# A change to a kernel

A Trainium2 kernel in raw Bass. Each change is traced through the code before it is run; then its result is given, and at the end why.

## The inputs

From the reference program:

~~~python
D_MODEL = 1024
BATCH = 1
SEQ = 256
DEPTH = 2
DEC_BATCH = 8
DEC_SEQ = 4
PAST_LEN = 2048
PAGE_SIZE = 128
N_MIXERS = 2
N_CONV_LAYERS = (DEPTH + N_MIXERS - 1) // N_MIXERS
N_RET_LAYERS = DEPTH // N_MIXERS
CONV_DIM = D_MODEL
CONV_WIDTH = 3
RET_HEADS = 4
RET_DK = D_MODEL // RET_HEADS
RET_DV = 2 * RET_DK
RET_CHUNK = 128
ROPE_BASE = 10000.0
N_MEM = 256
XA_HEADS = 4
XA_DIM = D_MODEL // XA_HEADS
XA_WIDTH = XA_HEADS * XA_DIM
N_GROUPS = 4
EXPERTS_PER_GROUP = 8
N_EXPERTS = N_GROUPS * EXPERTS_PER_GROUP
TOP_K_IN_GROUP = 2
EXPERT_FF = 256
EPS = 1e-6
CONV_MIX_W = 3 * CONV_DIM
CONV_IN = CONV_MIX_W + XA_WIDTH
CONV_OUT_IN = CONV_DIM + XA_WIDTH
RET_MIX_W = 2 * RET_HEADS * RET_DK + 2 * RET_HEADS * RET_DV
RET_IN = RET_MIX_W + XA_WIDTH
RET_OUT_IN = RET_HEADS * RET_DV + XA_WIDTH
kernel_name = 'hybrid_conv_retention_hmoe_step'
_drawn_inputs = setup_inputs
def setup_inputs(seed: int = 0) -> dict:
    key = jax.random.key(seed)
    ks = jax.random.split(key, 24)
    f32 = jnp.float32
    def nrm(k, shape, scale):
        return jax.random.normal(k, shape, f32) * scale
    return {
        'x_prompt': nrm(ks[0], (BATCH, SEQ, D_MODEL), 1.0),
        'x_sample': nrm(ks[1], (DEC_BATCH, DEC_SEQ, D_MODEL), 1.0),
        'state_conv': nrm(ks[2], (N_CONV_LAYERS, DEC_BATCH, CONV_WIDTH - 1, CONV_DIM), 1.0),
        'state_ret': nrm(ks[3], (N_RET_LAYERS, DEC_BATCH, RET_HEADS, RET_DK, RET_DV), 0.25),
        'cache_mem_k': nrm(ks[4], (DEPTH, DEC_BATCH, N_MEM, XA_HEADS, XA_DIM), 1.0),
        'cache_mem_v': nrm(ks[5], (DEPTH, DEC_BATCH, N_MEM, XA_HEADS, XA_DIM), 1.0),
        'mem_prompt': nrm(ks[6], (BATCH, N_MEM, D_MODEL), 1.0),
        'norm_mix': 1.0 + nrm(ks[7], (DEPTH, D_MODEL), 0.02),
        'norm_ffn': 1.0 + nrm(ks[8], (DEPTH, D_MODEL), 0.02),
        'mem_norm': 1.0 + nrm(ks[9], (DEPTH, D_MODEL), 0.02),
        'w_mem_kv': nrm(ks[10], (DEPTH, D_MODEL, 2 * XA_WIDTH), D_MODEL ** -0.5),
        'conv_w_in': nrm(ks[11], (N_CONV_LAYERS, D_MODEL, CONV_IN), D_MODEL ** -0.5),
        'conv_w': nrm(ks[12], (N_CONV_LAYERS, CONV_WIDTH, CONV_DIM), CONV_WIDTH ** -0.5),
        'conv_w_out': nrm(ks[13], (N_CONV_LAYERS, CONV_OUT_IN, D_MODEL), CONV_OUT_IN ** -0.5),
        'ret_w_in': nrm(ks[14], (N_RET_LAYERS, D_MODEL, RET_IN), D_MODEL ** -0.5),
        'ret_gn': 1.0 + nrm(ks[15], (N_RET_LAYERS, RET_HEADS * RET_DV), 0.02),
        'ret_w_out': nrm(ks[16], (N_RET_LAYERS, RET_OUT_IN, D_MODEL), RET_OUT_IN ** -0.5),
        'moe_w_group': nrm(ks[17], (DEPTH, D_MODEL, N_GROUPS), D_MODEL ** -0.5),
        'moe_w_router': nrm(ks[18], (DEPTH, D_MODEL, N_EXPERTS), D_MODEL ** -0.5),
        'moe_w_gate_up': nrm(ks[19], (DEPTH, N_EXPERTS, D_MODEL, 2 * EXPERT_FF), D_MODEL ** -0.5),
        'moe_w_down': nrm(ks[20], (DEPTH, N_EXPERTS, EXPERT_FF, D_MODEL), EXPERT_FF ** -0.5),
        'final_norm': 1.0 + nrm(ks[21], (D_MODEL,), 0.02),
    }
def setup_inputs(seed=0):
    import zlib
    import numpy as np
    out = dict(_drawn_inputs(seed))
    spreads = {}
    factors = {'mem_norm': 2.768, 'ret_gn': 3.099, 'final_norm': 2.752}
    for name, (base, spread) in spreads.items():
        noise = np.random.default_rng([zlib.crc32(name.encode()), seed]).standard_normal(out[name].shape)
        drawn = base * np.exp(spread * noise) if base else spread * noise
        out[name] = __import__('jax').numpy.asarray(drawn.astype(out[name].dtype))
    for name, factor in factors.items():
        out[name] = (out[name] * factor).astype(out[name].dtype)
    return out
~~~

## The kernel

This version passes the check below. Parts that the changes do not touch are left out, as marked.

~~~python
from contextlib import ExitStack
import numpy as np
import concourse.bass as bass
from concourse import mybir
F32 = mybir.dt.float32
I32 = mybir.dt.int32
U32 = mybir.dt.uint32
ALU = mybir.AluOpType
ACT = mybir.ActivationFunctionType
AX = mybir.AxisListType
P = 128
D = 1024
KD = D // P
TP, NB, NS = 256, 8, 4
TD = NB * NS
T = TP + TD
PAST = 2048
NM = 256
H = 4
# ... lines 20 to 24 left out
SLOT = 4096
R = 7
# ... lines 27 to 44 left out
def pack_sequence(l):
    out = []
    for i in range(PACKS):
# ... lines 48 to 50 left out
        if l == 0 and i in MEMORY_IN:
# ... lines 52 to 57 stand in the diff
         + [("kc1", c) for c in range(4)] + [("vc1", c) for c in range(4)] + [("rout", c) for c in range(8)])
# ... lines 59 to 68 left out
HELD_BEFORE = {("dn", (1, 2, 1)): ("gu", (1, 1, 1)), ("gu", (1, 3, 0)): ("gu", (1, 1, 2)),
# ... lines 70 to 76 stand in the diff
            ("decay", H * 2 * P), ("dmask", TD), ("inner", H * NS), ("tail", 2 * H), ("kvm", 2 * H), ("fold", P),
# ... lines 78 to 93 left out
def build(nc, a):
    with ExitStack() as ctx:
# ... lines 96 to 98 left out
        def S(name):
            if name not in sems:
                sems[name] = ctx.enter_context(nc.semaphore(name))
            return sems[name]
        ring = sb("ring", R * SLOT)
# ... lines 104 to 106 left out
        hT_ = sb("hT", KD * T)
        small = sb("small", 64)
        arena = sb("arena", 20992)
        bank = [ctx.enter_context(nc.psum_tensor(f"bank{i}", [P, 512], F32)) for i in range(8)]
        def C(name, rows=P):
            o, w = CC[name]
            return cst[0:rows, o:o + w]
        def G(name):
            o, w = PC[name]
            return par[:, o:o + w]
        def ar(off, n):
            return arena[:, off:off + n]
        def v3(ap, k):
            return ap.rearrange("p (k t) -> p k t", k=k)
        def v4(ap, o, k):
            return ap.rearrange("p (o k n) -> p o k n", o=o, k=k)
        HM1, KTO, VO, SQO, CATO, PHO, QMO = 0, 2048, 4096, 6144, 8448, 15360, 18688
        xT, hT = v3(xT_[:, :], KD), v3(hT_[:, :], KD)
        hm1 = v3(ar(HM1, KD * NM), KD)
        KT = v3(ar(KTO, 2048), 8)
        V = v3(ar(VO, 2048), 2)
        sq = v3(ar(SQO, KD * T), KD)
        cat = v3(ar(CATO, 24 * T), 24)
# ... lines 130 to 132 left out
        qx = v3(ar(PHO, 8 * T), 8)
# ... lines 134 to 136 left out
        half_t = T // 2
        quarter = SLOT // 4
        sums = [v4(ar(o, quarter), 2, 4) for o in (QMO, QMO + quarter, CATO + 8 * T)]
        mixed = [v3(ar(CATO + 16 * T + 2 * T * i, 2 * T), 4) for i in range(4)]
# ... lines 141 to 146 stand in the diff
        cvp = v3(ar(PHO + 2432, 16), 8)
        cvs = v3(ar(PHO + 2448, 128), 8)
# ... lines 149 to 152 left out
        qTh, kTh = v3(ar(PHO, 576), 2), v3(ar(PHO + 576, 576), 2)
        vtok = v3(ar(PHO + 2304, 1024), 2)
        s1, on = v3(ar(HM1, 1024), 2), v3(ar(HM1 + 1024, 1024), 2)
        ktail, ST = v3(ar(SQO, 512), 2), ar(SQO + 512, 384)
        rot = ar(SQO + 896, 288)
        dec = CATO + 16 * T
        early = v3(ar(CATO + 2048, KD * T), KD)
        cosr, sinr = ar(SQO + 1184, T), ar(SQO + 1472, T)
# ... lines 161 to 163 left out
        th = [ar(SQO + 1184 + 288 * i, T) for i in range(2)]
# ... lines 165 to 206 left out
        def slot(s):
# ... lines 208 to 214 stand in the diff
            return {0: (ar(CATO + 2048, half), ar(CATO + 4096, half)),
# ... lines 216 to 239 left out
        def rin_banks(c):
            return [bank[b][:, 0:T] for b in ((0, 1, 2, 3), None, (0, 1, 0, 1))[c % 3]] if c < 13 else \
                [bank[b][:, 0:T] for b in (4, 5, 4, 5)]
        X_BANKS = (0, 1, 5, 6)
# ... lines 244 to 249 stand in the diff
        COLLECTED = {"mem": 0, "mix0": 1, "mix1": 3}
        SUMS = {"mem": 0, "mix0": 1, "mix1": 2, "final": 3}
        NORM_DONE = {"mem": 16, "mix0": 24, "mix1": 32, "final": 40}
        def wait_used(eng, name):
            k, c = name
            if k in ("gu", "dn"):
                l, i, part = c
# ... lines 257 to 263 stand in the diff
                      "st": (f"state_stored{c % 2}", 16 * (c // 2 + 1))}[k]
            eng.wait_ge(S(sem), v)
            if k == "cin":
                eng.wait_ge(S("mixing"), mixed_by("s4", c))
        MIXING = {"c11": 1, "s4": 2, "u3": 3, "c22": 4, "s1": 5, "c21": 6, "s3": 7, "s2": 8, "c12": 9}
        def mixed_by(what, c):
# ... lines 270 to 275 stand in the diff
            return [v3(bank[4 * (c % 2) + n][:, 0:T], 2) for n in range(4)]
        @block.sync
        def _(sp):
# ... lines 279 to 353 left out
            for name in RING:
                for other in LOADED_AHEAD_OF.get(name, ()):
                    load_beside(other)
# ... lines 357 to 362 stand in the diff
                if n == 0:
                    sp.dma_start(slot(0)[:, half:SLOT], src[:, half:SLOT]).then_inc(S("landed0"), 16)
# ... lines 365 to 380 left out
        def _(pe):
# ... lines 382 to 800 left out
            def project_in(name, c, src, drained):
                outs = rin_banks(c) if name == "rin" else [bank[4 * (c % 2) + o][:, 0:T] for o in range(4)]
                w = landed(pe, (name, c)).rearrange("p (o k n) -> p o k n", o=4, k=KD)
                for o in range(4):
                    drained(c, o)
                    for k in range(KD):
                        if src is early and o == 0:
                            pe.wait_ge(S("early"), k + 1)
                        mm = pe.matmul(outs[o], w[:, o, k, :], src[:, k, :],
                                       start=(k == 0), stop=(k == KD - 1))
                    mm.then_inc(S(name + "_sum"), 1)
                    if src is early and o == 1:
                        norm_sum("mix1", T)
# ... lines 814 to 834 left out
            def conv_in(c):
# ... lines 836 to 843 left out
                pe.wait_ge(S("mixing"), mixed_by("s3", c))
                product(third, cin_quarter(c, 2), mixed[2], True)
                pe.wait_ge(S("mixing"), mixed_by("s2", c))
# ... lines 847 to 854 stand in the diff
                pe.wait_ge(S("mixing"), mixed_by("s4", c))
                pe.wait_ge(S("kept"), 3 * c + 2)
# ... lines 857 to 859 left out
# ... lines 860 to 865 stand in the diff
            pe.wait_ge(S("kv1_out"), 8)
            dec_t = slice(TP, T)
            def state_quad(h, n):
# ... lines 869 to 893 stand in the diff
                          skip_group_check=True).then_inc(S("d_fold"), 1)
# ... lines 895 to 913 left out
            def keys_and_scores(h):
# ... lines 915 to 937 left out
                for dt in range(2):
                    for j in range(4):
                        mm = pe.matmul(bank[5][32 * j:32 * j + 32, dt * P:(dt + 1) * P], kTh[:, dt, dec_t],
                                       C("ident"), start=True, stop=True, skip_group_check=True)
# ... lines 942 to 955 stand in the diff
                    pe.wait_ge(S("d_state"), 16 * h)
                for dt in range(2):
                    for c in range(2):
                        mm = pe.matmul(bank[2 + dt][:, :], ktail[:, c, dt * P:(dt + 1) * P], vtok[:, c, :],
                                       start=(c == 0), stop=(c == 1))
                    mm.then_inc(S("r_s1"), 1)
                pe.wait_ge(S("r_st"), h + 1)
                pe.wait_ge(S("kvar_ready"), 2 * h + 2)
                pe.matmul(bank[5][:, :], ST[:, 0:P], vtok[:, 0, :], start=True, stop=True).then_inc(S("r_o"), 1)
                pe.wait_ge(S("r_vdec"), h + 1)
                for c in range(2):
                    mm = pe.matmul(bank[6][:, :], ST[:, (1 + c) * P:(2 + c) * P], vtok[:, c, :],
# ... lines 968 to 973 stand in the diff
                        for j in range(4):
                            b = 4 * f + j
                            pe.matmul(bank[7][32 * j:32 * j + 32, :], qm[:, 2 * h + dt, 32 * b:32 * b + 32],
                                      st[:, j, dt, :], start=(f == 0 and dt == 0), stop=(j > 0 and f == 1 and dt == 1),
                                      skip_group_check=True)
# ... lines 979 to 982 left out
            def turn_outputs(h):
                for c in range(2):
                    pe.wait_ge(S("r_normed"), 2 * h + c + 1)
                    for e in range(4):
# ... lines 987 to 1001 stand in the diff
# ... lines 1002 to 1005 left out
                else:
                    if o == 2:
                        pe.wait_ge(S("r_normed"), 9)
# ... lines 1009 to 1018 stand in the diff
# ... lines 1019 to 1022 left out
        def _(act):
# ... lines 1024 to 1057 left out
            def memory_ahead(*js):
                for j in js:
# ... lines 1060 to 1065 left out
                    dst = KT[:, 2 * j:2 * j + 2, :] if c < 2 else v3(V[:, j % 2, (c - 2) * 512:(c - 1) * 512], 2)
                    act.activation(dst, v3(bank[KV_BANKS[1][j]][:, :], 2), ACT.Copy) \
                       .then_inc(S("kv1_out"), 1)
            def store_memory():
# ... lines 1070 to 1075 stand in the diff
                    act.wait_ge(S(f"state_stored{f}"), 16 * h)
                act.dma_start(a["out_rs"][2 * h + f], slot(AT[("st", 2 * h + f)] % R)) \
                    .then_inc(S(f"state_stored{f}"), 16)
            def attention(i):
# ... lines 1080 to 1202 left out
            squares("mix1", xT, T, lambda k: act.wait_ge(S("y_added"), KD * (PACKS - 1) + k + 1))
# ... lines 1204 to 1250 stand in the diff
            store_state(H - 1, 1)
# ... lines 1252 to 1260 left out
        def _(dve):
            def V_(ins):
                chain(dve, "vector_chain", ins)
# ... lines 1264 to 1272 left out
            def norm(name, src, dests, n):
                dve.wait_ge(S("ms_out"), SUMS[name] + 1)
                V_(dve.reciprocal(rstd[:, 0:n], ms[:, 0:n]))
                for dst, gname in dests:
                    for k in range(KD):
                        dve.scalar_tensor_tensor(out=dst[:, k, :], in0=src[:, k, :], scalar=G(gname)[:, k:k + 1],
                                                 in1=rstd[:, 0:n], op0=ALU.mult, op1=ALU.mult) \
                           .then_inc(S("normed"), 1)
            def memory_kv():
                for j in range(4, 8):
# ... lines 1283 to 1289 stand in the diff
# ... lines 1290 to 1306 left out
# ... lines 1307 to 1312 stand in the diff
# ... lines 1313 to 1562 left out
                dve.tensor_tensor(sums[0], cin_quarter(c, 2), cin_quarter(c, 3), ALU.add).then_inc(S("mixing"), 1)
# ... lines 1564 to 1567 left out
                dve.tensor_tensor(sums[1], sums[0], cin_quarter(c, 0), ALU.subtract).then_inc(S("mixing"), 1)
            def outputs(c):
                top, side, third, fifth = cin_banks(c)
                dve.wait_ge(S("cin_sum"), 7 * c + 2)
                dve.wait_ge(S("kept"), 3 * c + 1)
                dve.tensor_tensor(z[:, 0:2, 0:half_t], kept, side, ALU.add).then_inc(S("mixing"), 1)
                if c == 0:
                    dve.wait_ge(S("kv_sum"), 8)
                dve.wait_ge(S("mixing"), mixed_by("s2", c))
                dve.tensor_tensor(sums[2], cin_quarter(c, 1), sums[1], ALU.subtract).then_inc(S("mixing"), 1)
                dve.wait_ge(S("cin_sum"), 7 * c + 4)
# ... lines 1579 to 1588 stand in the diff
                dve.tensor_tensor(z[:, 2:4, 0:half_t], u_sb, side, ALU.add).then_inc(S("mixing"), 1)
# ... lines 1590 to 1608 stand in the diff
                                     z[:, 1, TP:T].rearrange("p (b t) -> p b t", b=NB), ALU.mult))
# ... lines 1610 to 1618 left out
# ... lines 1619 to 1628 stand in the diff
            dve.wait_ge(S("y_added"), KD * PACKS)
            for k in range(KD):
                dve.tensor_scalar(early[:, k, :], xT[:, k, :], G("mix1")[:, k:k + 1], None, ALU.mult) \
# ... lines 1632 to 1637 left out
            dve.tensor_tensor(cosr, C("cos"), rstd, ALU.mult).then_inc(S("turned_cos"), 1)
            dve.tensor_tensor(sinr, C("sin"), rstd, ALU.mult).then_inc(S("turned_cos"), 1)
# ... lines 1640 to 1658 stand in the diff
                                            qTh[:, dt, TP:T].rearrange("p (b s) -> p b s", s=NS),
                                            inner.unsqueeze(1).to_broadcast([P, NB, NS]), ALU.mult)
# ... lines 1661 to 1670 stand in the diff
# ... lines 1671 to 1683 left out
                dve.tensor_tensor(STd[g, :], bank[4][g, 3 * P:3 * P + TD], C("dmask")[g, :], ALU.mult).then_inc(S("r_std"), 1)
                dve.wait_ge(S("r_dec"), h + 1)
# ... lines 1686 to 1697 stand in the diff
                    dst = cat[:, 4 * h:4 * h + 4, q * P:(q + 1) * P]
                    ins = dve.tensor_tensor(dst, dst, v3(bank[5 + q][:, :], 4), ALU.mult)
# ... lines 1700 to 1705 stand in the diff
            dve.wait_ge(S("r_oturn"), 9)
            for e in range(4):
                dst = cat[:, 0:16, TP:T].rearrange("p (h e) t -> p h e t", e=4)[:, :, e, :]
                ins = dve.tensor_tensor(dst, dst, bank[7][:, e * P:(e + 1) * P].rearrange("p (h t) -> p h t", h=H),
                                        ALU.mult)
                if e < 3:
                    V_(ins)
# ... lines 1713 to 1719 stand in the diff
# ... lines 1720 to 1722 left out
        def _(pool):
# ... lines 1724 to 1747 left out
            pool.dma_start(a["out_cvp"], cvp).then_inc(S("mixer_stored"), 16)
            pool.dma_start(a["out_cvs"], cvs).then_inc(S("mixer_stored"), 16)
# ... lines 1750 to 1760 stand in the diff
# ... lines 1761 to 1812 left out
def lay_out(x):
# ... lines 1814 to 1831 left out
    for h in range(H):
# ... lines 1833 to 1838 stand in the diff
    o["kc"] = np.ascontiguousarray(x["cache_mem_k"].reshape(2, 4, 2, NM, 8, P).transpose(0, 1, 5, 2, 4, 3)
# ... lines 1840 to 1877 left out
~~~

## The check

Each version is built for the chip and then run in the instruction-level simulator with its race detector on. The run must end, and the outputs must be finite and agree with the reference within bounds. A version can fail by a data race, a semaphore race, a deadlock, NaN or inf, wrong values, a read of memory that it has not written, or a refusal by the build. The simulator fills memory that was never written with NaN and refuses most reads of bytes that still belong to an earlier tile. The race detector takes semaphore waits and drains, with what follows from them, as order. Queue order serves between TensorE's matmuls and transposes, except in the row-tile case below; on another engine it does not order a compute instruction's write after an earlier compute instruction's read, whatever the distance. It also counts as data races, when nothing orders them, two engines on one PSUM bank and 32-partition quadrant, reads included; two matmuls from different row tiles of one tiling mode into one bank and quadrant; and two Pool instructions in which different Q7 cores both read or both write the same 16 partitions, the cores being counted from each operand's start partition. A wait on an engine's compute instruction covers its earlier compute instructions. Most reads of SBUF or PSUM bytes last written under another tensor's name are refused, padding included.

## Change 1, to the kernel above

~~~diff
--- before.py
+++ after.py
@@ -52,6 +52,8 @@
             out.append(("kv1", MEMORY_IN[i]))
         out += [("dn", (l, i, n)) for n in range(2)]
     return out
+HOLD = 3
+RIN_BLOCKS = (2, 3, 5, 6, 8, 9, 11, 12)
 SEQ_B = ([("rin", 0)]
          + [x for h in range(H) for x in [("rin", 3 * h + c) for c in (1, 2, 3)] + [("st", 2 * h + f) for f in range(2)]]
          + [("rin", 13)]
@@ -70,7 +72,10 @@
                ("dn", (0, 2, 1)): ("gu", (0, 1, 1)), ("dn", (0, 2, 0)): ("gu", (0, 1, 2))}
 SPLIT = ("gu", (1, 2, 0))
 RING = [name for name in SEQ if name not in EXTRA]
+for held in range(HOLD + 1):
+    RING.insert(RING.index(("rin", 0)) + 1 + R * held, ("held", held))
 AT = {name: n for n, name in enumerate(RING)}
+LOADS = {name: sum(1 for m in range(n % R, n + 1, R) if RING[m][0] != "held") for n, name in enumerate(RING)}
 SPILL_AT = {("dn", (l, PACKS - 1, 1)): l for l in range(2)}
 def constant_columns():
     cols = [("ident", P), ("ones", P), ("tri", P), ("cos", T), ("sin", T),
@@ -141,6 +146,12 @@
         z = v3(ar(CATO + 8 * T + quarter, 4 * T), 4)
         kept = v3(ar(PHO + 2752, T), 2)
         u_sb = v3(ar(PHO + 2752 + T, T), 2)
+        held = AT[("held", 0)] % R * SLOT
+        turned_ = [v3(ring[:, held + 2 * T * i:held + 2 * T * i + 2 * T], 4) for i in range(4)]
+        first_w = [v3(ring[:, held + 8 * T + 512 * o:held + 8 * T + 512 * o + 512], 4) for o in range(2)]
+        second_w = [v3(ring[:, held + 8 * T + 1024:held + 8 * T + 1536], 4), v3(ar(SQO + 1760, 512), 4)]
+        zr = v3(ar(PHO, 4 * T), 4)
+        kept_r, u_r, rot2 = v3(ar(PHO + 4 * T, T), 2), v3(ar(PHO + 5 * T, T), 2), ar(PHO + 6 * T, T)
         full = [ar(SQO + 576 + 306 * i, 306) for i in range(2)]
         yc = [ar(SQO + 1188 + 288 * i, T) for i in range(2)]
         stc = v3(ar(PHO + 2304, 128), 8)
@@ -208,7 +219,7 @@
             return ring[:, s * SLOT:(s + 1) * SLOT]
         def landed(eng, name):
             n = AT[name]
-            eng.wait_ge(S(f"landed{n % R}"), 16 * (n // R + 1))
+            eng.wait_ge(S(f"landed{n % R}"), 16 * LOADS[name])
             return slot(n % R)
         def beside(name):
             half, waves = SLOT // 2, CC["cos"][0]
@@ -244,6 +255,7 @@
         SPREAD = ((2, 3, 4), (0, 1, 4))
         JOBS = (0, 1, None, 2, 3, 4, 5, 6, 7)
         DECODE = JOBS.index(None)
+        GATE_ORDER = (2, 3, 0, 1)
         counts = {}
         block = ctx.enter_context(nc.Block())
         NORM = {"mem": 0, "mix0": 1, "ffn0": 2, "mix1": 3, "ffn1": 4, "final": 5}
@@ -257,7 +269,8 @@
                 eng.wait_ge(S("gu_sum" if k == "gu" else "y_sum"), (4 if k == "gu" else 2) * (PACKS * l + i) + part + 1)
                 return
             sem, v = {"kv0": ("kv_sum", 2 * (c + 1)), "kv1": ("kv_sum", 8 + 2 * (c + 1)),
-                      "cin": ("cin_sum", 7 * c + 6), "rin": ("rin_sum", 4 * (c + 1)),
+                      "cin": ("cin_sum", 7 * c + 6), "rin": ("rin_sum", rin_count(c + 1, 0) if k == "rin" else 0),
+                      "held": ("rin_sum", rin_count(RIN_BLOCKS[-1], 7)),
                       "kc0": ("dec_scores", c + 1), "kc1": ("dec_scores", 4 + c + 1),
                       "vc0": ("dec_pv", c + 1), "vc1": ("dec_pv", 4 + c + 1),
                       "cout": ("proj", 2 * (c + 1)), "rout": ("proj", 8 + c + 1),
@@ -270,6 +283,22 @@
             if what in ("s1", "s3", "s2"):
                 return ("s1", "s3", "s2").index(what) + 1 if c == 0 else 3 + 9 * (c - 1) + MIXING[what]
             return 3 + 9 * c + ({"c21": 5, "c12": 6}[what] if c == 7 and what in ("c21", "c12") else MIXING[what])
+        CIN_MIXED, CIN_KEPT = 3 + 9 * 7 + 6, 3 * 8
+        def rin_count(c, p):
+            return sum(7 if d in RIN_BLOCKS else 4 for d in range(c)) + p
+        def rin_mixed(what, c):
+            return CIN_MIXED + 4 + 5 * RIN_BLOCKS.index(c) + ("c11", "u3", "c22", "c21", "c12").index(what) + 1
+        def rin_kept(what, c):
+            return CIN_KEPT + 3 * RIN_BLOCKS.index(c) + ("p1", "u2", "p5").index(what) + 1
+        def rin_summed(what, c):
+            return 5 * RIN_BLOCKS.index(c) + {"s3": 1, "s2": 3, "s1": 4, "s4": 5}[what]
+        def rin_quarter(c, q):
+            w = slot(AT[("rin", c)] % R)[:, q * quarter:(q + 1) * quarter]
+            return [v3(w[:, 512 * o:512 * o + 512], 4) for o in range(2)]
+        def rin_whole(c, q):
+            return slot(AT[("rin", c)] % R)[:, q * quarter:(q + 1) * quarter]
+        def block_banks(c):
+            return [v3(bank[b][:, 0:T], 2) for b in ((0, 1, 7, 4) if c % 3 == 2 else (0, 1, 2, 3))]
         def cin_quarter(c, q):
             return v4(slot(AT[("cin", c)] % R)[:, q * quarter:(q + 1) * quarter], 2, 4)
         def cin_banks(c):
@@ -357,6 +386,8 @@
                 if name == ("gu", (1, 0, 0)):
                     load_first_half()
                 n = AT[name]
+                if name[0] == "held":
+                    continue
                 if n >= R:
                     wait_used(sp, RING[n - R])
                 src = source(name)
@@ -847,8 +878,6 @@
                 pe.wait_ge(S("kept"), 3 * c + 1)
                 product(top, sums[1], mixed[1], False)
                 pe.wait_ge(S("mixing"), mixed_by("s1", c))
-                if c >= 2:
-                    pe.wait_ge(S("kept"), 3 * (c - 2) + 3)
                 product(fifth, sums[0], mixed[0], True)
                 pe.wait_ge(S("mixing"), mixed_by("c11", c))
                 product(side, cin_quarter(c, 3), mixed[3], True)
@@ -860,6 +889,7 @@
             pe.wait_ge(S("mixing"), mixed_by("c12", 6))
             pe.wait_ge(S("qx_out0"), 7)
             attention(0)
+            pe.wait_ge(S("conv_out"), 8)
             project_out(0, 16)
             route(0)
             experts(0)
@@ -869,25 +899,67 @@
                 half, dt = divmod(n, 2)
                 pe.wait_ge(S("kvar_ready"), 2 * h + half + 1)
                 pe.wait_ge(S("r_vdec"), h + 1)
-                if n == 0 and h + 1 < H:
-                    pe.wait_ge(S("roped"), h + 2)
-                elif n == 0:
-                    pe.wait_ge(S("qx_out1"), 1)
+                if n == 0:
+                    pe.wait_ge(S("mixing"), rin_mixed("c12", 3 * h + 3))
                 for j in range(4):
                     if n:
                         pe.wait_ge(S("d_state"), 16 * h + 4 * (n - 1) + j + 1)
                     g = slice(32 * j, 32 * j + 32)
                     pe.matmul(bank[j][:, :], kvar[half][g, dt * P:(dt + 1) * P], vdec[g, :],
                               start=True, stop=True).then_inc(S("d_add"), 1)
-            def query_drained(c, o):
-                h = c // 3
-                if h and o < 2:
-                    pe.wait_ge(S("r_gg"), 4 * (h - 1) + 3 + o)
-                elif h:
-                    pe.wait_ge(S("r_s1out"), 2 * (h - 1) + o - 1)
-                if h and o == 2:
-                    fold_outputs(h - 1)
+            def block_product(out, w, x, first):
+                for o in range(2):
+                    for k in range(4):
+                        mm = pe.matmul(out[:, o, :], w[o][:, k, :], x[:, k, :], start=(first and o == 0 and k == 0),
+                                       stop=(k == 3), skip_group_check=True)
+                mm.then_inc(S("rin_sum"), 1)
+            def block_in(c, begins, between):
+                top, side, third, fifth = block_banks(c)
+                landed(pe, ("rin", c))
+                begins("top")
+                block_product(top, rin_quarter(c, 0), hT[:, 0:4, 0:half_t], True)
+                begins("side")
+                block_product(side, rin_quarter(c, 1), hT[:, 4:8, 0:half_t], True)
+                begins("third")
+                pe.wait_ge(S("mixing"), CIN_MIXED + 4)
+                pe.wait_ge(S("sums"), rin_summed("s3", c))
+                block_product(third, rin_quarter(c, 2), turned_[2], True)
+                pe.wait_ge(S("sums"), rin_summed("s2", c))
+                pe.wait_ge(S("kept"), rin_kept("p1", c))
+                block_product(top, second_w, turned_[1], False)
+                between()
+                begins("fifth")
+                pe.wait_ge(S("sums"), rin_summed("s1", c))
+                block_product(fifth, first_w, turned_[0], True)
+                pe.wait_ge(S("mixing"), rin_mixed("c11", c))
+                block_product(side, rin_quarter(c, 3), turned_[3], True)
+                pe.wait_ge(S("sums"), rin_summed("s4", c))
+                pe.wait_ge(S("kept"), rin_kept("u2", c))
+                block_product(top, rin_quarter(c, 1), hT[:, 4:8, half_t:T], False)
+            def query_begins(h):
+                def begins(what):
+                    if what == "top":
+                        pe.wait_ge(S("mixing"), rin_mixed("c12", 3 * h + 2))
+                    elif what == "side":
+                        pe.wait_ge(S("mixing"), rin_mixed("c21", 3 * h + 2))
+                    else:
+                        pe.wait_ge(S("r_s1out"), 2 * h + (1 if what == "third" else 2))
+                return begins
+            def gate_begins(h):
+                def begins(what):
+                    if what == "top" and h:
+                        pe.wait_ge(S("d_state"), 16 * (h - 1) + 13)
+                    elif what == "side" and h:
+                        pe.wait_ge(S("d_state"), 16 * (h - 1) + 14)
+                    elif what == "third":
+                        pe.wait_ge(S("r_ktail"), 2 * h + 2)
+                    elif what == "fifth":
+                        pe.wait_ge(S("r_st"), h + 1)
+                        pe.wait_ge(S("r_std"), h + 1)
+                return begins
             def fold_outputs(h):
+                pe.wait_ge(S("mixing"), rin_mixed("c22", 3 * h + 2))
+                pe.wait_ge(S("kept"), rin_kept("p5", 3 * h + 2))
                 pe.wait_ge(S("d_ocr"), h + 1)
                 pe.wait_ge(S("r_std"), h + 1)
                 pe.matmul(bank[4][32 * h:32 * h + 32, :], C("fold")[:, 0:TD], ocr, start=True, stop=True,
@@ -942,14 +1014,6 @@
                 mm.then_inc(S("r_dec"), 1)
                 pe.wait_ge(S("r_vpart"), h + 1)
                 pe.matmul(bank[6][:, :], C("fold"), ocr, start=True, stop=True).then_inc(S("r_vfold"), 1)
-            def gate_drained(c, o):
-                h = c // 3
-                if o < 2 and h:
-                    pe.wait_ge(S("d_state"), 16 * (h - 1) + 13 + o)
-                elif o >= 2:
-                    pe.wait_ge(S("r_gg"), 4 * h + o - 1)
-                if o == 2:
-                    retention(h)
             def retention(h):
                 pe.wait_ge(S("r_ktail"), 2 * h + 2)
                 if h:
@@ -968,6 +1032,7 @@
                                    start=(c == 0), stop=(c == 1))
                 mm.then_inc(S("r_o"), 1)
             def cross_states(h):
+                pe.wait_ge(S("mixing"), rin_mixed("u3", 3 * h + 2))
                 for f in range(2):
                     st = landed(pe, ("st", 2 * h + f)).rearrange("p (j d n) -> p j d n", j=4, d=2)
                     for dt in range(2):
@@ -987,15 +1052,15 @@
                         mm = pe.transpose(bank[5 + c][:, e * P:(e + 1) * P], on[:, c, e * P:(e + 1) * P], C("ident"))
                     mm.then_inc(S("r_oturn"), 1)
             QUAD_AFTER = {(0, 7): 0, (1, 3): 1, (1, 7): 2}
-            project_in("rin", 0, early, query_drained)
+            project_in("rin", 0, early, lambda c, o: None)
             pe.wait_ge(S("normed"), NORM_DONE["mix1"])
             for h in range(H):
                 values(h)
                 keys_and_scores(h)
-                project_in("rin", 3 * h + 2, hT, gate_drained)
+                block_in(3 * h + 2, gate_begins(h), lambda: retention(h))
                 cross_states(h)
                 turn_outputs(h)
-                project_in("rin", 3 * h + 3, hT, query_drained)
+                block_in(3 * h + 3, query_begins(h), lambda: fold_outputs(h))
             def last_drained(c, o):
                 if o == 0:
                     pe.wait_ge(S("d_odec"), H)
@@ -1009,10 +1074,10 @@
                         for e in range(4):
                             mm = pe.transpose(bank[7][:, e * P:(e + 1) * P], on[:, 0, e * P:(e + 1) * P], C("ident"))
                         mm.then_inc(S("r_oturn"), 1)
-                    pe.wait_ge(S("qx_out1"), o)
+                    pe.wait_ge(S("qx_out1"), o - 1)
                     state_quad(H - 1, o)
             project_in("rin", 13, hT, last_drained)
-            pe.wait_ge(S("qx_out1"), 1)
+            pe.wait_ge(S("qx_out1"), 4)
             pe.wait_ge(S("d_state"), 64)
             pe.wait_ge(S("d_out"), 1)
             attention(1)
@@ -1070,6 +1135,15 @@
                 act.wait_ge(S("kv1_out"), 8)
                 act.dma_start(a["out_mk"][1], KT).then_inc(S("outputs_stored"), 16)
                 act.dma_start(a["out_mv"][1].rearrange("(m p) n -> p m n", p=P), V).then_inc(S("outputs_stored"), 16)
+            def keep(c, what):
+                top, side, third, fifth = block_banks(c)
+                act.wait_ge(S("rin_sum"), rin_count(c, {"p1": 1, "u2": 4, "p5": 5}[what]))
+                if what == "p1" and c != RIN_BLOCKS[0]:
+                    act.wait_ge(S("mixing"), rin_mixed("c12", RIN_BLOCKS[RIN_BLOCKS.index(c) - 1]))
+                if what == "p5":
+                    act.wait_ge(S("mixing"), rin_mixed("c11", c))
+                act.activation(u_r if what == "u2" else kept_r, fifth if what == "p5" else top, ACT.Copy) \
+                   .then_inc(S("kept"), 1)
             def store_state(h, f):
                 act.wait_ge(S("d_state"), 16 * h + 8 * (f + 1))
                 if h:
@@ -1204,47 +1278,46 @@
             for h in range(H):
                 c = 3 * h + 1
                 for q in range(2):
-                    act.wait_ge(S("rin_sum"), 4 * c + q + 1)
+                    act.wait_ge(S("rin_sum"), rin_count(c, q + 1))
                     act.activation(vtok[:, q, :], bank[4 + q][:, :], ACT.Copy).then_inc(S("r_vtok"), 1)
-                act.wait_ge(S("rin_sum"), 4 * c + 4)
+                act.wait_ge(S("rin_sum"), rin_count(c, 4))
                 act.activation(ocr, bank[6][:, :], ACT.Copy).then_inc(S("r_vpart"), 1)
                 if h:
                     store_state(h - 1, 0)
                 act.wait_ge(S("r_vfold"), h + 1)
                 act.activation(vdec, bank[6][:, :], ACT.Copy).then_inc(S("r_vdec"), 1)
-                for o in range(4):
-                    act.wait_ge(S("rin_sum"), 4 * (c + 1) + o + 1)
-                    bk = rin_banks(c + 1)[o]
-                    if 4 * h + o >= 2:
-                        act.wait_ge(S("r_gate"), 4 * h + o - 1)
-                    act.activation(th[o % 2], bk, ACT.Tanh, scale=0.5).then_inc(S("r_tanh"), 1)
-                    act.activation(cat[:, 4 * h + o, :], bk, ACT.Copy, scale=G("gn")[:, 4 * h + o:4 * h + o + 1]) \
-                       .then_inc(S("r_gg"), 1)
-                    if o == 0 and h:
-                        store_state(h - 1, 1)
-                    if o == 1:
-                        for dt in range(2):
-                            act.wait_ge(S("r_s1"), 2 * h + dt + 1)
-                            if h and dt == 0:
-                                act.wait_ge(S("mixer_stored"), 32 + 16 * h)
-                            act.activation(s1[:, dt, :], bank[2 + dt][:, :], ACT.Copy).then_inc(S("r_s1out"), 1)
+                c = 3 * h + 2
+                keep(c, "p1")
+                keep(c, "u2")
+                if h:
+                    store_state(h - 1, 1)
+                for dt in range(2):
+                    act.wait_ge(S("r_s1"), 2 * h + dt + 1)
+                    if h and dt == 0:
+                        act.wait_ge(S("mixer_stored"), 32 + 16 * h)
+                    act.activation(s1[:, dt, :], bank[2 + dt][:, :], ACT.Copy).then_inc(S("r_s1out"), 1)
+                keep(c, "p5")
+                for n, o in enumerate(GATE_ORDER):
+                    act.wait_ge(S("mixing"), rin_mixed("c21" if o >= 2 else "c12", c))
+                    if 4 * h + n >= 2:
+                        act.wait_ge(S("r_gate"), 4 * h + n - 1)
+                    act.activation(th[n % 2], zr[:, o, :], ACT.Tanh, scale=0.5).then_inc(S("r_tanh"), 1)
+                    act.activation(cat[:, 4 * h + o, :], zr[:, o, :], ACT.Copy,
+                                   scale=G("gn")[:, 4 * h + o:4 * h + o + 1]).then_inc(S("r_gg"), 1)
                 act.wait_ge(S("d_cross"), h + 1)
                 act.activation(ocr, bank[7][:, :], ACT.Copy).then_inc(S("d_ocr"), 1)
-                if h == H - 1:
-                    for o in range(2):
-                        act.wait_ge(S("rin_sum"), 4 * 12 + o + 1)
-                        act.activation(qx[:, o, :], rin_banks(12)[o], ACT.Copy)
+                c = 3 * h + 3
+                keep(c, "p1")
+                keep(c, "u2")
                 act.wait_ge(S("d_fold"), h + 1)
                 g = slice(32 * h, 32 * h + 32)
                 act.activation(odec[g, :], bank[4][g, :], ACT.Copy).then_inc(S("d_odec"), 1)
+                keep(c, "p5")
                 if h == 0:
                     store_memory()
-            for o in range(2, 4):
-                act.wait_ge(S("rin_sum"), 4 * 12 + o + 1)
-                ins = act.activation(qx[:, o, :], rin_banks(12)[o], ACT.Copy)
-            ins.then_inc(S("qx_out1"), 1)
+            act.wait_ge(S("mixing"), rin_mixed("c12", 12))
             for o in range(4):
-                act.wait_ge(S("rin_sum"), 4 * 13 + o + 1)
+                act.wait_ge(S("rin_sum"), rin_count(13, o + 1))
                 act.activation(qx[:, 4 + o, :], rin_banks(13)[o], ACT.Copy).then_inc(S("qx_out1"), 1)
                 if o == 2:
                     store_state(H - 1, 0)
@@ -1283,7 +1356,7 @@
                     dve.wait_ge(S("kv_sum"), j + 1)
                     dve.tensor_copy(V[:, j % 2, (j // 2 - 2) * 512:(j // 2 - 1) * 512], bank[j][:, :]) \
                        .then_inc(S("v_out"), 1)
-            def attention(i, xo):
+            def attention(i, xo, between=lambda: None):
                 qd = qx[:, :, TP:T].rearrange("p h (b s) -> p h b s", s=NS)
                 dve.tensor_copy(qm_diag, qd).then_inc(S("qmask_x"), 1)
                 def maximum(q):
@@ -1307,6 +1380,7 @@
                 maximum(1)
                 normalise(0)
                 normalise(1)
+                between()
                 maximum(2)
                 for q in range(2, 9):
                     if q + 1 < 9:
@@ -1579,10 +1653,10 @@
                 dve.wait_ge(S("kept"), 3 * c + 2)
                 dve.tensor_tensor(u_sb, u_sb, third, ALU.add).then_inc(S("mixing"), 1)
                 dve.wait_ge(S("mixing"), mixed_by("u3", c))
-                dve.wait_ge(S("kept"), 3 * c + 3)
+                dve.wait_ge(S("cin_sum"), 7 * c + 5)
                 if c:
                     dve.wait_ge(S("qx_out0"), c)
-                dve.tensor_tensor(z[:, 2:4, half_t:T], u_sb, kept, ALU.add).then_inc(S("mixing"), 1)
+                dve.tensor_tensor(z[:, 2:4, half_t:T], u_sb, fifth, ALU.add).then_inc(S("mixing"), 1)
                 if c + 1 < 8:
                     first_sum(c + 1)
                 dve.wait_ge(S("cin_sum"), 7 * c + 6)
@@ -1590,19 +1664,15 @@
                 if c + 1 < 8:
                     next_sums(c + 1)
                 dve.wait_ge(S("cin_sum"), 7 * c + 7)
+                dve.wait_ge(S("kept"), 3 * c + 3)
                 dve.tensor_tensor(z[:, 0:2, half_t:T], kept, top, ALU.add).then_inc(S("mixing"), 1)
             first_sum(0)
             next_sums(0)
             memory_kv()
-            for c in range(8):
+            def convolve(c):
                 f, y = full[c % 2], yc[c % 2]
                 fd = f[:, 258:306].rearrange("p (b t) -> p b t", b=NB)
                 yd = y[:, TP:T].rearrange("p (b t) -> p b t", b=NB)
-                if c == 0:
-                    dve.wait_ge(S("states_in"), 16)
-                dve.memset(f[:, 0:2], 0.0)
-                dve.tensor_copy(fd[:, :, 0:2], stc[:, c, :].rearrange("p (b t) -> p b t", b=NB))
-                outputs(c)
                 dve.wait_ge(S("mixing"), mixed_by("c12", c))
                 dve.tensor_tensor(f[:, 2:258], z[:, 0, 0:TP], z[:, 1, 0:TP], ALU.mult)
                 V_(dve.tensor_tensor(fd[:, :, 2:6], z[:, 0, TP:T].rearrange("p (b t) -> p b t", b=NB),
@@ -1619,10 +1689,19 @@
                 dve.tensor_copy(cvs[:, c, :].rearrange("p (b t) -> p b t", b=NB), fd[:, :, 4:6])
                 dve.wait_ge(S("mixing"), mixed_by("c21", c))
                 dve.tensor_tensor(cat[:, c, :], y, z[:, 2, :], ALU.mult).then_inc(S("conv_out"), 1)
-            dve.wait_ge(S("conv_out"), 8)
+            for c in range(8):
+                f = full[c % 2]
+                fd = f[:, 258:306].rearrange("p (b t) -> p b t", b=NB)
+                if c == 0:
+                    dve.wait_ge(S("states_in"), 16)
+                dve.memset(f[:, 0:2], 0.0)
+                dve.tensor_copy(fd[:, :, 0:2], stc[:, c, :].rearrange("p (b t) -> p b t", b=NB))
+                outputs(c)
+                if c < 7:
+                    convolve(c)
             dve.wait_ge(S("qx_out0"), 8)
             dve.wait_ge(S("queries_zeroed"), 1)
-            attention(0, 8)
+            attention(0, 8, lambda: convolve(7))
             residual(0)
             route(0)
             experts(0)
@@ -1640,19 +1719,63 @@
             dve.wait_ge(S("early"), KD)
             for k in range(KD):
                 dve.tensor_tensor(hT[:, k, :], early[:, k, :], rstd, ALU.mult).then_inc(S("normed"), 1)
+            def token_blocks():
+                dve.wait_ge(S("normed"), NORM_DONE["mix1"])
+                dve.tensor_tensor(turned_[2], late_t[:, 4:8], late_t[:, 0:4], ALU.subtract).then_inc(S("mixing"), 1)
+                dve.tensor_tensor(turned_[0], late_t[:, 0:4], early_t[:, 0:4], ALU.subtract).then_inc(S("mixing"), 1)
+                dve.wait_ge(S("mixing"), CIN_MIXED + 2)
+                dve.tensor_tensor(turned_[1], late_t[:, 4:8], turned_[0], ALU.subtract).then_inc(S("mixing"), 1)
+                dve.wait_ge(S("mixing"), CIN_MIXED + 3)
+                dve.tensor_tensor(turned_[3], early_t[:, 4:8], turned_[1], ALU.subtract).then_inc(S("mixing"), 1)
+            def first_outputs(c):
+                top, side, third, fifth = block_banks(c)
+                dve.wait_ge(S("rin_sum"), rin_count(c, 2))
+                dve.wait_ge(S("kept"), rin_kept("p1", c))
+                dve.tensor_tensor(zr[:, 0:2, 0:half_t], kept_r, side, ALU.add).then_inc(S("mixing"), 1)
+                dve.wait_ge(S("rin_sum"), rin_count(c, 4))
+                dve.wait_ge(S("kept"), rin_kept("u2", c))
+                dve.tensor_tensor(u_r, u_r, third, ALU.add).then_inc(S("mixing"), 1)
+            def later_outputs(c):
+                top, side, third, fifth = block_banks(c)
+                dve.wait_ge(S("rin_sum"), rin_count(c, 5))
+                dve.wait_ge(S("mixing"), rin_mixed("u3", c))
+                dve.tensor_tensor(zr[:, 2:4, half_t:T], u_r, fifth, ALU.add).then_inc(S("mixing"), 1)
+                dve.wait_ge(S("rin_sum"), rin_count(c, 6))
+                dve.tensor_tensor(zr[:, 2:4, 0:half_t], u_r, side, ALU.add).then_inc(S("mixing"), 1)
+            def last_output(c):
+                top, side, third, fifth = block_banks(c)
+                dve.wait_ge(S("rin_sum"), rin_count(c, 7))
+                dve.wait_ge(S("kept"), rin_kept("p5", c))
+                dve.tensor_tensor(zr[:, 0:2, half_t:T], kept_r, top, ALU.add).then_inc(S("mixing"), 1)
+            def rope_in_place(x):
+                V_(dve.tensor_tensor(rot, x[:, 1, :], C("sin"), ALU.mult))
+                V_(dve.tensor_tensor(rot2, x[:, 0, :], C("sin"), ALU.mult))
+                V_(dve.tensor_tensor(x[:, 0, :], x[:, 0, :], C("cos"), ALU.mult))
+                V_(dve.tensor_tensor(x[:, 1, :], x[:, 1, :], C("cos"), ALU.mult))
+                V_(dve.tensor_tensor(x[:, 0, :], x[:, 0, :], rot, ALU.subtract))
+                V_(dve.tensor_tensor(x[:, 1, :], x[:, 1, :], rot2, ALU.add))
             def rope(h):
-                bk = rin_banks(3 * h)
-                cos, sin = (C("cos"), C("sin")) if h else (cosr, sinr)
-                if h == 0:
+                if h:
+                    dve.wait_ge(S("r_gg"), 4 * h)
+                    first_outputs(3 * h)
+                    later_outputs(3 * h)
+                    dve.wait_ge(S("mixing"), rin_mixed("c21", 3 * h))
+                    rope_in_place(kTh)
+                    last_output(3 * h)
+                    dve.wait_ge(S("mixing"), rin_mixed("c12", 3 * h))
+                    rope_in_place(qTh)
+                else:
+                    bk = rin_banks(0)
                     dve.wait_ge(S("turned_cos"), 2)
-                for n, dst in ((0, qTh), (2, kTh)):
-                    dve.wait_ge(S("rin_sum"), 12 * h + n + 2)
-                    V_(dve.tensor_tensor(dst[:, 0, :], bk[n], cos, ALU.mult))
-                    V_(dve.tensor_tensor(rot, bk[n + 1], sin, ALU.mult))
-                    V_(dve.tensor_tensor(dst[:, 0, :], dst[:, 0, :], rot, ALU.subtract))
-                    V_(dve.tensor_tensor(dst[:, 1, :], bk[n], sin, ALU.mult))
-                    V_(dve.tensor_tensor(rot, bk[n + 1], cos, ALU.mult))
-                    V_(dve.tensor_tensor(dst[:, 1, :], dst[:, 1, :], rot, ALU.add))
+                    for n, dst in ((0, qTh), (2, kTh)):
+                        dve.wait_ge(S("rin_sum"), rin_count(0, n + 2))
+                        V_(dve.tensor_tensor(dst[:, 0, :], bk[n], cosr, ALU.mult))
+                        V_(dve.tensor_tensor(rot, bk[n + 1], sinr, ALU.mult))
+                        V_(dve.tensor_tensor(dst[:, 0, :], dst[:, 0, :], rot, ALU.subtract))
+                        V_(dve.tensor_tensor(dst[:, 1, :], bk[n], sinr, ALU.mult))
+                        V_(dve.tensor_tensor(rot, bk[n + 1], cosr, ALU.mult))
+                        V_(dve.tensor_tensor(dst[:, 1, :], dst[:, 1, :], rot, ALU.add))
+                    token_blocks()
                 inner = C("inner")[:, h * NS:(h + 1) * NS]
                 for dt in range(2):
                     ins = dve.tensor_tensor(qm_diag[:, 2 * h + dt],
@@ -1661,10 +1784,11 @@
                     if dt == 0:
                         V_(ins)
                 ins.then_inc(S("roped"), 1)
-            def gate(n):
-                dve.wait_ge(S("r_tanh"), n + 1)
-                dve.wait_ge(S("r_gg"), n + 1)
-                dve.scalar_tensor_tensor(out=cat[:, n, :], in0=th[n % 2], scalar=1.0, in1=cat[:, n, :],
+            def gate(h, n):
+                o = 4 * h + GATE_ORDER[n]
+                dve.wait_ge(S("r_tanh"), 4 * h + n + 1)
+                dve.wait_ge(S("r_gg"), 4 * h + n + 1)
+                dve.scalar_tensor_tensor(out=cat[:, o, :], in0=th[n % 2], scalar=1.0, in1=cat[:, o, :],
                                          op0=ALU.add, op1=ALU.mult).then_inc(S("r_gate"), 1)
             for h in range(H):
                 rope(h)
@@ -1686,12 +1810,13 @@
                 for f in range(2):
                     dve.tensor_scalar(kvar[f], bank[5][:, 0:256], C("kvm")[:, 2 * h + f:2 * h + f + 1], None,
                                       ALU.mult).then_inc(S("kvar_ready"), 1)
-                gate(4 * h)
-                gate(4 * h + 1)
+                first_outputs(3 * h + 2)
                 group_norm([bank[5][:, :], bank[6][:, :]], [on[:, 0, :], on[:, 1, :]],
                            lambda q: dve.wait_ge(S("r_o"), 2 * h + q + 1), h)
-                gate(4 * h + 2)
-                gate(4 * h + 3)
+                later_outputs(3 * h + 2)
+                last_output(3 * h + 2)
+                for n in range(4):
+                    gate(h, n)
                 dve.wait_ge(S("r_gate"), 4 * h + 4)
                 for q in range(2):
                     dve.wait_ge(S("r_oturn"), 2 * h + q + 1)
@@ -1700,6 +1825,10 @@
                     if q == 0:
                         V_(ins)
                 ins.then_inc(S("r_head"), 1)
+            dve.wait_ge(S("r_gg"), 4 * H)
+            first_outputs(12)
+            later_outputs(12)
+            last_output(12)
             group_norm([odec], [on[:, 0, :]], lambda q: dve.wait_ge(S("d_odec"), H), H)
             states_out(H - 1, 0)
             states_out(H - 1, 1)
@@ -1713,7 +1842,8 @@
             ins.then_inc(S("d_out"), 1)
             states_out(H - 1, 2)
             states_out(H - 1, 3)
-            dve.wait_ge(S("qx_out1"), 5)
+            dve.wait_ge(S("qx_out1"), 4)
+            dve.wait_ge(S("mixing"), rin_mixed("c12", 12))
             attention(1, 16)
             residual(1)
             route(1)
@@ -1750,11 +1880,39 @@
             pool.wait_ge(S("mixer_stored"), 32)
             route(0)
             experts(0)
+            def block_sums(c):
+                landed(pool, ("rin", c))
+                before = RIN_BLOCKS[RIN_BLOCKS.index(c) - 1] if c != RIN_BLOCKS[0] else None
+                pool.tensor_tensor(rin_whole(c, 2), rin_whole(c, 0), rin_whole(c, 2), ALU.subtract) \
+                    .then_inc(S("sums"), 1)
+                if before:
+                    pool.wait_ge(S("rin_sum"), rin_count(before, 4))
+                pool.wait_ge(S("sums"), rin_summed("s3", c))
+                for o in range(2):
+                    pool.tensor_tensor(second_w[o], rin_quarter(c, 3)[o], rin_quarter(c, 2)[o], ALU.subtract) \
+                        .then_inc(S("sums"), 1)
+                if before:
+                    pool.wait_ge(S("rin_sum"), rin_count(before, 5))
+                pool.wait_ge(S("sums"), rin_summed("s2", c))
+                for o in range(2):
+                    ins = pool.tensor_tensor(first_w[o], second_w[o], rin_quarter(c, 0)[o], ALU.add)
+                ins.then_inc(S("sums"), 1)
+            def last_sum(c):
+                pool.wait_ge(S("rin_sum"), rin_count(c, 2))
+                for o in range(2):
+                    ins = pool.tensor_tensor(rin_quarter(c, 1)[o], rin_quarter(c, 1)[o], second_w[o], ALU.subtract)
+                ins.then_inc(S("sums"), 1)
+            pool.wait_ge(S("mixing"), CIN_MIXED + 4)
             for h in range(H):
+                pool.wait_ge(S("roped"), h + 1)
+                block_sums(3 * h + 2)
+                last_sum(3 * h + 2)
                 pool.wait_ge(S("r_var"), h + 1)
                 pool.tensor_tensor(gv[:, 0:2], mv[:, 1:4:2], C("neghalf")[:, 0:2], ALU.pow).then_inc(S("r_pow"), 1)
                 pool.wait_ge(S("r_s1out"), 2 * h + 2)
                 pool.dma_start(a["out_rp"][h], s1).then_inc(S("mixer_stored"), 16)
+                block_sums(3 * h + 3)
+                last_sum(3 * h + 3)
             pool.wait_ge(S("r_var"), H + 1)
             pool.tensor_tensor(gv[:, 0:1], mv[:, 1:2], C("neghalf")[:, 0:1], ALU.pow).then_inc(S("r_pow"), 1)
             route(1)
@@ -1833,6 +1991,8 @@
         heads += [w[:, 256 * h:256 * h + 256], w[:, 1024 + 256 * h:1280 + 256 * h],
                   w[:, 2048 + DV * h:2048 + DV * h + DV], w[:, 4096 + DV * h:4096 + DV * h + DV]]
     o["rin"] = tiles(np.concatenate(heads + [w[:, 6144:]], 1), KD, 4)
+    for c in RIN_BLOCKS:
+        o["rin"][c] = o["rin"][c].reshape(P, 2, 2, 2, 4, P).transpose(0, 1, 3, 2, 4, 5).reshape(P, SLOT)
     for h in range(H):
         o["rin"][3 * h + 1] = heads[4 * h + 2].reshape(KD, P, DV).transpose(1, 0, 2).reshape(P, SLOT)
     o["rout"] = tiles(x["ret_w_out"][0], 24, 1)
~~~

### Trace

1. Hunks in order.
- `HOLD`, `RIN_BLOCKS`, `("held", n)` entries in `RING`, `LOADS`: one ring slot is reserved and the `landed` counts skip it.
- New views `turned_`, `first_w`, `second_w[0]` in the held slot, `second_w[1]` at SQO+1760, `zr`, `kept_r`, `u_r`, `rot2` at PHO.
- `landed`, `GATE_ORDER`, `wait_used` ("rin", "held"), count helpers, `block_banks`; sync skips held loads.
- PE `conv_in` loses a `kept` wait; PE waits for `conv_out` 8.
- PE `state_quad`, `block_in`, `fold_outputs`, `cross_states`, `last_drained`: banks 0-4 and 7; `rin_sum`, `sums`, `kept`, `mixing`, `qx_out1`.
- ACT `keep`, gate loop reading `zr`, tail of `qx_out1`.
- DVE `attention(between)`, `outputs` reading `fifth`, `convolve(7)` moved.
- DVE `token_blocks`, block outputs, `rope_in_place`, `gate`.
- Pool `block_sums`, `last_sum`; host re-layout of `rin`.

2. Ring. With p the index of `("rin", 0)`, held entries land at p+1, p+8, p+15, p+22, all on one slot. The entry at p+29 waits for `rin_count(12, 7)`. Sum over d<12: seven blocks of 7 and five of 4 give 69, plus 7 is 76, the last product of block 12. `LOADS` counts only real loads, so `landed` values fit. Are earlier readers of the slot finished before `token_blocks` writes it? The entry at p-6 belongs to the layer-0 experts, and DVE has passed `y_added` `KD * PACKS`, which follows them.

3. Space. `turned_` takes 4×576 = 2304 floats, `first_w` 2304..3328, `second_w[0]` 3328..3840, inside 4096. `second_w[1]` is SQO+1760..2272; `sinr` and `th[1]` end at 1760 and `sq` at 2304. `zr` is PHO..PHO+1152, the same bytes as `qTh` (rows 0:2) and `kTh` (rows 2:4). `kept_r`, `u_r`, `rot2` end at PHO+2016, below `vtok` at 2304. For c=12, `zr` is `qx[:, 0:4]`. Nothing grows.

4. Counts. `mixed_by("c12", 7)` = 3+63+6 = 72 = `CIN_MIXED`. Four token blocks give 76; `rin_mixed("c11", 2)` = 77, and DVE increments in the order c11, u3, c22, c21, c12. Pool per block: s3 1, two for s2 (3), s1 4, s4 5, as `rin_summed` says. `kept` continues from 24 with p1, u2, p5. `qx_out1` now reaches 4, and the waits before `attention(1)` are 4.

5. Names. `late_t` and `early_t` in `token_blocks` are not defined in printed lines; lines 1313-1562 are left out. PE uses `hT` halves for the same operands.

6. Arithmetic. With q0..q3 = A11, A12, A21, A22 after the re-layout and early/late columns B·1/B·2: `turned_` = B12-B11, B22-T1, B22-B12, B21-T2. Pool forms A11-A21, `second_w` = A22-A11+A21 -... precisely q3-q2' = A22-A11+A21, `first_w` = A21+A22, q1' = A12-`second_w`. `top` = P1+P6, c11 = P1+P2, u3 = u2+P7, c22 = u3+P5. `side` restarts with A22(B21-T2) = -P4, so c21 = u3-P4. c12 = P5 + u2 + P3. These are Winograd's identities.

7. PSUM bits. The Trainium skill, "PSUM — Partial Sum Buffer", states that a first matmul clears the bits of the whole bank and a later one overwrites where the bit is clear. `start=(first and o == 0 and k == 0)` clears once; o=1 overwrites, and later products accumulate into `top`.

8. Deadlock question at h=0. PE `third` needs `r_ktail` 2, `mixing` 76, `sums` 1; Pool needs `roped` 1, which `rope(0)` gives after `token_blocks`. `retention(0)` needs `kvar_ready`, which DVE raises before `first_outputs(2)`; that needs only `rin_sum` counts 2 and 4, already issued. `group_norm` needs `r_pow`; Pool reaches it after `last_sum(2)`, waiting on count 2 only. ACT `keep(3,"u2")` needs Pool `block_sums(3)`, which needs `r_s1out` 2, issued earlier on ACT. No cycle appears.

9. Banks of the gate block (0, 1, 7, 4). `top` restart: `d_state` 16(h-1)+13. For DVE's c12 read of the previous block, the order comes through `state_quad` n=0 `rin_mixed("c12", 3h+3)`. The second `top` product waits on p1, the third on u2. Bank 4: `fifth` waits on `r_st`, `r_std`; `fold_outputs` waits on c22 and p5. Bank 7: `cross_states` waits on u3. Two readers on bank 4: DVE c22 waits on `rin_sum` count 5 and u3; ACT `keep(c,"p5")` waits on count 5 and `rin_mixed("c11", c)`. Both then read `fifth`. Is either ordered after the other? ACT: p5 waits on `mixing` 77 (c=2), while c22 is increment 79. DVE `later_outputs`: waits before c22 are `rin_sum` 5, `mixing` u3, nothing on `kept` 27; DVE awaits `kept` p5 only in `last_output`.

10. Indirect order for c=2. Before `later_outputs(2)` DVE runs `group_norm`, waiting on `r_o` and presumably `r_pow`. `r_o` is raised by PE before `fifth`. Pool raises `r_pow` after `r_var`, with no ACT p5 behind it; the body of `group_norm` is left out. For c=3 the case is fully printed: `rope(1)` waits on `r_gg` 4, then `first_outputs(3)` (kept p1, u2), then `later_outputs(3)` reads `fifth` = bank 3. ACT before `keep(3,"p5")` waits on `d_fold` 1. `fold_outputs(0)` waits on c22 and p5 of block 2, not block 3. So ACT's read of bank 3 follows count 5 and c11 only, and DVE's read follows count 5 and u3 only. Neither follows the other.

11. The Trainium skill, same page, states that a ScalarE read and a VectorE read on one bank and quadrant collide, and the check counts them as a race. Both reads cover all 128 partitions of `fifth`.

12. The conv hunk has the same shape. `outputs` now reads `fifth` after `cin_sum` 7c+5, and the wait on `kept` 3c+3 moved after it. The removed PE wait on `kept` 3(c-2)+3 before `product(fifth…)` and the operand `kept` in the old sum both indicate that ACT's third copy reads `fifth`. The ACT code for it is left out, so whether it waits on c22 there is not settled. In the old code, that copy overwrote `kept` before c22, so it could not wait on c22, and the diff leaves it unchanged. The pair is then unordered from c=0.

13. Remaining places. `convolve(7)` inside attention writes `cat[:, 7]`, covered by PE's `conv_out` 8 wait. Pool overwrites q2 after reading q0, and q1 after count 2. Pool's `second_w` rewrite follows count 4 of the previous block. Pool operands are all SBUF and start at partition 0. DVE operands hold at most one PSUM input.

14. Forecast. Counts, space and arithmetic hold, and no deadlock shows. The unordered ACT and DVE reads of `fifth` exist on every schedule: probably first in the conv layer, and by printed lines at `keep(3,"p5")` against `later_outputs(3)` on bank 3. An undefined name would fail earlier, but no printed line shows one. A PSUM bank conflict, reported as a data race, is expected.

Verdict before the run: it fails with a data race (chance of passing: 7 in 100).

### Result

The version failed with a data race.

~~~text
PsumBankConflict: PSUM bank conflict (core 0): Activation READ(bank3) and the earlier DVE READ(bank3) both use PSUM bank 3, partitions 0-31, and nothing orders them: the earlier instruction is DVE instruction #65 and engine Activation is only synchronized with DVE instructions through #62.
Prior Instruction I-6686 : DVE TensorTensor wait:S[cin_sum]>=5 out=[dt.float32@arena_set+12496:[[20992, 128], [288, 2], [1, 144]]] in=[dt.float32@arena_set+18400:[[20992, 128], [1, 288]], dt.float32@bank3_set:[[512, 128], [1, 288]]] op=AluOpType.add  update:S[mixing]++1
Current Instruction I-5685 : ACT Activation wait:S[mixing]>=4 out=[dt.float32@arena_set+18112:[[20992, 128], [1, 288]]] in=[dt.float32@bank3_set:[[512, 128], [1, 288]], 0, 1, 0] func=ActivationFunctionType.Copy  update:S[kept]++1
~~~

## Trying a fix

Step 12 found this: DVE I-6686 with `cin_sum` >= 5 is c22 of block 0, and ACT I-5685 with `mixing` >= 4 is the third copy, both reading `bank3`. Step 10 has the same pair in `rin`. DVE must await that copy before either read.

~~~diff
--- before.py
+++ after.py
@@ -1655,4 +1655,5 @@
                 dve.wait_ge(S("mixing"), mixed_by("u3", c))
                 dve.wait_ge(S("cin_sum"), 7 * c + 5)
+                dve.wait_ge(S("kept"), 3 * c + 3)
                 if c:
                     dve.wait_ge(S("qx_out0"), c)
@@ -1739,4 +1740,5 @@
                 top, side, third, fifth = block_banks(c)
                 dve.wait_ge(S("rin_sum"), rin_count(c, 5))
+                dve.wait_ge(S("kept"), rin_kept("p5", c))
                 dve.wait_ge(S("mixing"), rin_mixed("u3", c))
                 dve.tensor_tensor(zr[:, 2:4, half_t:T], u_r, fifth, ALU.add).then_inc(S("mixing"), 1)
~~~

Both reads of `fifth` now follow ACT's copy. The conv wait stands where the old kernel had it. In `rin`, `keep(c, "p5")` needs `c11` but no later output of its block, so no cycle appears, and `last_output` already awaits the same count. No count or space total moves. The risk is a second fault in left-out lines, on banks 4 to 7 or in the moved `convolve(7)`, since the run stopped in the first block. Chance of passing: 62 in 100.

The patched version passed the check.

The passing run confirms that the patched version has no unordered pair left that the check sees; it was not run on a chip. The two added waits cure the fault. They give up the overlap of the colliding reads and also the order in which VectorE reads first. The wait in `later_outputs` was not tested alone. "DVE must await that copy" is too strong: in `rin`, `keep(c, "p5")` could wait for `rin_mixed("c22", c)` instead. The later `kept` waits in `outputs` and `last_output` are now redundant.

## Why change 1 failed

The deciding rule, from the check and from the Trainium skill, "PSUM — Partial Sum Buffer", is that two engines on one bank and quadrant at once collide, reads included; the check reports such a pair when nothing orders it. Before the change, VectorE's c22 in the conv blocks waited for the copy and then read `kept` from SBUF, so it did not touch that bank.

By the skill page, a chip is harmed whenever the reads overlap: `PSUM_COLLISION`, status 1004, mostly wrong data read.

The trace in hindsight. Step 12 decided it. It inferred ScalarE's copy, whose own lines are left out, from the removed PE wait and the old operand `kept`; the message settles that doubt. Steps 9 and 10 found the same fault in the `rin` blocks, which the patched version also mends; it was never run to failure. Step 8 has one slip that changes nothing: `first_outputs(2)` needs not only `rin_sum` counts 2 and 4 but also `kept` p1 and u2, which ScalarE raises after counts 1 and 4 of the same block, so still no cycle arises. Step 5 rested on left-out definitions of `late_t` and `early_t`; the passing run settles that they exist. Steps 2 and 10 leaned on left-out expert and `group_norm` code.

To carry over. When a change makes VectorE read a PSUM tile directly instead of ScalarE's SBUF copy of it, check that one of the two reads is ordered after the other, by a wait on the other's semaphore or through a further engine; a shared wait on the matmul count leaves both free to read one bank and quadrant at once.
